# A change to a kernel

A Trainium2 kernel in Tile. Each change is traced through the code before it is run; then its result is given, and at the end why.

## The inputs

From the reference program:

~~~python
D_MODEL = 1024
BATCH = 1
SEQ = 512
DEPTH = 2
CHUNK = 64
Q_BLOCK = 128
ROPE_THETA = 10000.0
EPS = 1e-6
D_FF = 2816
N_BRANCH = 4
MIX_WIDTH = 512
DA_HEADS = 4
DA_QK_DIM = 64
DA_V_DIM = 128
GLA_HEADS = 4
GLA_DK = 64
GLA_DV = 128
GLA_GATE_RANK = 16
GLA_GATE_TAU = 16.0
SSD_HEADS = 8
SSD_HEAD_DIM = 64
SSD_GROUPS = 2
SSD_STATE = 128
SSD_CONV = 4
SSD_INNER = SSD_HEADS * SSD_HEAD_DIM
SSD_CONV_DIM = SSD_INNER + 2 * SSD_GROUPS * SSD_STATE
RW_HEADS = 8
RW_HEAD = 64
RW_DIM = RW_HEADS * RW_HEAD
RW_DECAY_RANK = 64
RW_A_RANK = 64
RW_GATE_RANK = 128
RW_DECAY_SCALE = 0.606531
RW_GN_EPS = 64e-5
DA_SIZES = (DA_HEADS * 2 * DA_QK_DIM, DA_HEADS * 2 * DA_QK_DIM, DA_HEADS * DA_V_DIM)
GLA_SIZES = (GLA_HEADS * GLA_DK, GLA_HEADS * GLA_DK, GLA_HEADS * GLA_DV, GLA_HEADS * GLA_DV, GLA_GATE_RANK)
SSD_SIZES = (SSD_INNER, SSD_CONV_DIM, SSD_HEADS)
RW_SIZES = (RW_DIM, RW_DIM, RW_DIM, RW_DECAY_RANK, RW_A_RANK, RW_GATE_RANK)
GATE_COLS = N_BRANCH * D_MODEL
~~~

The reference program's inputs, by name, type and shape:

~~~text
x: float32 [1, 512, 1024]
ffn1_norm: float32 [2, 1024]
ffn1_wg: float32 [2, 1024, 2816]
ffn1_wu: float32 [2, 1024, 2816]
ffn1_wd: float32 [2, 2816, 1024]
mix_norm: float32 [2, 1024]
w_in: float32 [2, 1024, 10520]
da_lambda_q1: float32 [2, 64]
da_lambda_k1: float32 [2, 64]
da_lambda_q2: float32 [2, 64]
da_lambda_k2: float32 [2, 64]
da_norm: float32 [2, 128]
gla_gate_w2: float32 [2, 16, 256]
gla_gate_b: float32 [2, 256]
gla_norm: float32 [2, 128]
ssd_conv_w: float32 [2, 4, 1024]
ssd_conv_b: float32 [2, 1024]
ssd_dt_bias: float32 [2, 8]
ssd_a_log: float32 [2, 8]
ssd_d: float32 [2, 8]
ssd_norm: float32 [2, 512]
rw_mu: float32 [2, 1792]
rw_w0: float32 [2, 512]
rw_w2: float32 [2, 64, 512]
rw_a0: float32 [2, 512]
rw_a2: float32 [2, 64, 512]
rw_g2: float32 [2, 128, 512]
rw_k_k: float32 [2, 512]
rw_k_a: float32 [2, 512]
rw_r_k: float32 [2, 512]
rw_norm_w: float32 [2, 512]
rw_norm_b: float32 [2, 512]
w_branch: float32 [2, 4, 512, 1024]
gate_b: float32 [2, 4, 1024]
w_out: float32 [2, 1024, 1024]
ffn2_norm: float32 [2, 1024]
ffn2_wg: float32 [2, 1024, 2816]
ffn2_wu: float32 [2, 1024, 2816]
ffn2_wd: float32 [2, 2816, 1024]
final_norm: float32 [1024]
~~~

## The kernel

This version passes the check below. Parts that the changes do not touch are left out, as marked.

~~~python
import math
from contextlib import ExitStack, contextmanager
from functools import partial
import numpy as np
import concourse.bass as bass
import concourse.tile as tile
from concourse import mybir
F32 = mybir.dt.float32
F32R = mybir.dt.float32r
I32 = mybir.dt.int32
AF = mybir.ActivationFunctionType
ALU = mybir.AluOpType
AX = mybir.AxisListType
PSUM = bass.MemoryType.PSUM
DRAM = bass.MemoryType.DRAM
L, S, D, F, NFT = 2, 512, 1024, 2816, 22
EPS = 1e-6
NG, NR = 19, 30
NORM_PRIO = 200
TAIL = 3
SLACK = (1.0, 2.0)
TAGS = (("os", "os", "rs", "rs"), ("oy", "oy", "pb", "pb"))
BANKS = {"pb": 2, "rs": 2, "os": 2, "oy": 2}
GN_EPS = 64e-5
DECAY = 0.606531
NT = 4
NC = 8
DA_Q, DA_K, DA_V = 0, 512, 1024
GLA_Q, GLA_K, GLA_V, GLA_OG, GLA_LR = 1536, 1792, 2048, 2560, 3072
SSD_Z, SSD_XBC, SSD_DT = 3088, 3600, 4624
RW_R, RW_K, RW_V, RW_WA, RW_G = 4632, 5144, 5656, 6168, 6296
GATES = 6424
FEAT = (
# ... lines 34 to 41 left out
FEAT_AT = {n: i for i, (n, _) in enumerate(FEAT)}
TOK = [("dq", DA_Q), ("dk", DA_K), ("dv", DA_V), ("gv", GLA_V), ("og", GLA_OG), ("z", SSD_Z)]
TOK_AT = {n: i for i, (n, _) in enumerate(TOK)}
PRM = {}
# ... lines 46 to 52 left out
NPRM = _n
ROW = {"dt_bias": (0, 8), "a_log": (8, 8), "ssd_d": (16, 8)}
NROW = 24
CST = {}
_n = 0
for _name, _w in (
    ("bones", 128), ("hsel", 2), ("rwmask", 128), ("tri", 64), ("tribd", 128), ("gtbd", 128), ("ones2", 256),
    ("cos", 128), ("sin", 128),
):
    CST[_name] = (_n, _w)
    _n += _w
NCST = _n
class Body:
    def __init__(self, tc, a, layers=L):
        self.tc, self.nc, self.a = tc, tc.nc, a
        self.layers = layers
    def tt(self, out, in0, in1, op, eng=None):
        return (eng or self.nc.vector).tensor_tensor(out=out, in0=in0, in1=in1, op=op)
    def mul(self, out, in0, in1, eng=None):
        return self.tt(out, in0, in1, ALU.mult, eng)
    def add(self, out, in0, in1, eng=None):
        return self.tt(out, in0, in1, ALU.add, eng)
    def sub(self, out, in0, in1, eng=None):
        return self.tt(out, in0, in1, ALU.subtract, eng)
    def ts(self, out, in0, s1, op0, s2=None, op1=None, eng=None):
        kw = {} if op1 is None else {"op1": op1}
        return (eng or self.nc.vector).tensor_scalar(out=out, in0=in0, scalar1=s1, scalar2=s2, op0=op0, **kw)
    def stt(self, out, in0, s, in1, op0, op1):
        return self.nc.vector.scalar_tensor_tensor(out=out, in0=in0, scalar=s, in1=in1, op0=op0, op1=op1)
    def act(self, out, in_, func, **kw):
        return self.nc.scalar.activation(out=out, in_=in_, func=func, **kw)
    def rsqrt(self, y, a, pool, tag):
        nc = self.nc
        shape = list(a.shape)
        t = pool.tile(shape, F32, tag=tag + "t", name=tag + "t")
        nc.vector.tensor_scalar(
            out=t.bitcast(I32), in0=a.bitcast(I32), scalar1=1, scalar2=None, op0=ALU.logical_shift_right
        )
        nc.vector.tensor_scalar(
            out=y.bitcast(I32), in0=t.bitcast(I32), scalar1=-1.0, scalar2=1597463007.0, op0=ALU.mult, op1=ALU.add
        )
        for _ in range(3):
            self.stt(t, y, -0.5, y, ALU.mult, ALU.mult)
            self.mul(t, t, a)
            self.stt(y, t, 1.5, y, ALU.add, ALU.mult)
    def rsqrt_neg_half(self, hm, pool):
        t = pool.tile([128, 1], F32, tag="nrt", bufs=4, name="nrt")
        y = pool.tile([128, 1], F32, tag="nry", bufs=4, name="nry")
        self.ts(t.bitcast(I32), hm.bitcast(I32), 1, ALU.logical_shift_right)
        self.ts(y.bitcast(I32), t.bitcast(I32), -1.0, ALU.mult, 1597463007.0 + 2.0**30 - 2.0**22, ALU.add)
        for _ in range(3):
            self.stt(t, y, hm[:, 0:1], y, ALU.mult, ALU.mult)
            self.stt(y, t, 1.5, y, ALU.add, ALU.mult)
        return y
    def keep(self, t):
        self.nc.gpsimd.memset(t, 1.0)
        self.nc.gpsimd.memset(t[:, 0:512:64], 0.0)
        return t
    @contextmanager
    def prio(self, d):
        self.tc.cur_priority += d
        yield
        self.tc.cur_priority -= d
    def chained(self, last, fn):
        if last is None:
            return fn()
        with self.tc.issue_after(last.ins):
            return fn()
    def unit(self, ap, lo="dve"):
        nc = self.nc
        raw = self.wp.tile([128, 1024], F32, tag="wraw", name="wraw")
        nc.sync.dma_start(out=raw, in_=ap)
        hi = self.wp.tile([128, 1024], F32R, tag="whi", name="whi")
        low = self.wp.tile([128, 1024], F32R, tag="wlo", name="wlo")
        nc.scalar.copy(hi, raw)
        eng = nc.gpsimd if lo == "pool" else nc.vector
        eng.tensor_tensor(out=low, in0=raw, in1=hi.bitcast(F32), op=ALU.subtract)
        return hi, low
    def mm3(self, ps, lh, ll, rh, rl, first, last):
        mm = self.nc.tensor.matmul
        mm(out=ps, lhsT=lh, rhs=rh, start=first, stop=False)
        mm(out=ps, lhsT=lh, rhs=rl, start=False, stop=False)
        return mm(out=ps, lhsT=ll, rhs=rh, start=False, stop=last)
    def feat(self, ap):
        hi, low = self.unit(ap)
        ps = self.small("pb")
        for k in range(8):
            c = slice(k * 128, (k + 1) * 128)
            self.mm3(ps, hi[:, c], low[:, c], self.xh[:, k, :], self.xl[:, k, :], k == 0, k == 7)
        return ps
    def feat2(self, aps):
        ws = [self.unit(ap, "pool") for ap in aps]
        pss = [self.small("pb") for _ in aps]
        last = None
        for h in range(2):
            n = slice(256 * h, 256 * h + 256)
            for (hi, low), ps in zip(ws, pss):
                for k in range(8):
                    c = slice(k * 128, (k + 1) * 128)
                    last = self.chained(last if k == 0 else None, lambda: self.mm3(
                        ps[:, n], hi[:, c], low[:, c], self.xh[:, k, n], self.xl[:, k, n], k == 0, k == 7))
        return pss
    def tok(self, units, lh, ll, tags=("pb", "pb", "oy", "oy"), tail=0):
        mm = self.nc.tensor.matmul
        pst = [self.small(t) for t in tags]
        nk = 2 * len(units)
        def one(t, k, hi, low):
            lt = slice(t * 128, (t + 1) * 128)
            c = slice((k % 2) * 512, (k % 2 + 1) * 512)
            mm(out=pst[t], lhsT=lh(k)[:, lt], rhs=hi[:, c], start=k == 0, stop=False)
            mm(out=pst[t], lhsT=lh(k)[:, lt], rhs=low[:, c], start=False, stop=False)
            mm(out=pst[t], lhsT=ll(k)[:, lt], rhs=hi[:, c], start=False, stop=k == nk - 1)
        n = len(units) - tail
        for u, ap in enumerate(units[:n]):
            w = self.unit(ap)
            for k in (2 * u, 2 * u + 1):
                for t in range(NT):
                    one(t, k, *w)
        ws = [self.unit(ap) for ap in units[n:]]
        for t in range(NT):
            for j, w in enumerate(ws):
                for k in (2 * (n + j), 2 * (n + j) + 1):
                    one(t, k, *w)
        return pst
    def small(self, name, shape=(128, 512)):
        return self.pp.tile(list(shape), F32, tag=name, bufs=BANKS[name], name=name)
    def gain_row(self, gain, pool):
        g = pool.tile([128, 1024], F32, tag="grow", bufs=1, name="grow")
        self.nc.sync.dma_start(out=g, in_=gain.partition_broadcast(128))
        return g
    def norm(self, *args, **kw):
        with self.prio(-NORM_PRIO):
            self.norm_(*args, **kw)
    def norm_(self, x, gain, pool, out=None, g=None):
        nc = self.nc
        if out is None:
            self.xh = self.xp.tile([128, 8, 512], F32R, tag="xh", name="xh")
            self.xl = self.xp.tile([128, 8, 512], F32R, tag="xl", name="xl")
        if g is None:
            g = self.gain_row(gain, pool)
        for t in range(NT):
            hm = [pool.tile([128, 1], F32, tag=f"hm{h}", bufs=4, name="hm") for h in range(2)]
            for h in range(2):
                junk = pool.tile([128, 512], F32, tag="junk", bufs=1, name="junk")
                ss = pool.tile([128, 1], F32, tag=f"ss{h}", bufs=4, name="ss")
                self.act(junk, x[t][h], AF.Square, accum_out=ss)
                self.ts(hm[h], ss, -0.5 / D, ALU.mult, hm[0][:, 0:1] if h else -0.5 * EPS, ALU.add)
            r = self.rsqrt_neg_half(hm[1], pool)
            xn = [pool.tile([128, 512], F32, tag="xn", bufs=6, name="xn") for _ in range(2)]
            for h in range(2):
                self.stt(xn[h], x[t][h], r[:, 0:1], g[:, h * 512 : (h + 1) * 512], ALU.mult, ALU.mult)
                if out is not None:
                    nc.sync.dma_start(out=out[t * 128 : (t + 1) * 128, h * 512 : (h + 1) * 512], in_=xn[h])
                    continue
                ps = self.small("os", (128, 4, 128))
                for k in range(4):
                    nc.tensor.transpose(ps[:, k, :], xn[h][:, k * 128 : (k + 1) * 128], self.ident)
                o = (slice(None), slice(4 * h, 4 * h + 4), slice(t * 128, (t + 1) * 128))
                nc.scalar.copy(self.xh[o], ps)
                self.sub(self.xl[o], ps, self.xh[o].bitcast(F32))
    def store_x(self, x, dst):
        for t in range(NT):
            for h in range(2):
                self.nc.sync.dma_start(
                    out=dst[t * 128 : (t + 1) * 128, h * 512 : (h + 1) * 512], in_=x[t][h]
                )
    def load_x(self, src, pool, tag, tiles=range(NT)):
        x = []
        for t in tiles:
            row = []
            for h in range(2):
                v = pool.tile([128, 512], F32, tag=tag, bufs=8, name="x")
                self.nc.sync.dma_start(out=v, in_=src[t * 128 : (t + 1) * 128, h * 512 : (h + 1) * 512])
                row.append(v)
            x.append(row)
        return x
    def ffn(self, i, xsrc, xdst, gain, out=None):
        nc, tc, a = self.nc, self.tc, self.a
        with tc.tile_pool(name=f"ffn{i}", bufs=1, reuse_waits="tile") as fp:
            hh = fp.tile([128, NFT, 512], F32R, name="hh")
            hl = fp.tile([128, NFT, 512], F32R, name="hl")
            for f in range(NFT):
                if f == 0:
                    psg, psu = self.feat2([a["ffn_gu"][i, f, 0], a["ffn_gu"][i, f, 1]])
                else:
                    psg = self.feat(a["ffn_gu"][i, f, 0])
                    psu = self.feat(a["ffn_gu"][i, f, 1])
                s = fp.tile([128, 512], F32, tag="s", bufs=2, name="s")
                self.act(s, psg, AF.Silu)
                self.mul(s, s, psu)
                nc.scalar.copy(hh[:, f, :], s)
                self.sub(hl[:, f, :], s, hh[:, f, :].bitcast(F32))
            x = self.load_x(xsrc, fp, "x")
            for h in range(2):
                units = [a["ffn_d"][i, h, j] for j in range(11)]
                pst = self.tok(units, lambda k: hh[:, k, :], lambda k: hl[:, k, :], TAGS[h], tail=TAIL * h)
                for t in range(NT):
                    self.stt(x[t][h], pst[t], 0.5, x[t][h], ALU.mult, ALU.add)
            if xdst is not None:
                self.store_x(x, xdst)
            self.norm(x, gain, fp, out)
    def p(self, name, i=0, n=1):
        o = PRM[name][0] + i
        return self.prm[:, o : o + n]
    def c(self, name):
        o, w = CST[name]
        return self.cst[:, o : o + w]
    def row(self, name):
        o, w = ROW[name]
        return self.rows[:, o : o + w]
    def mix(self, l, xsrc, xdst, gain):
        nc, tc, a = self.nc, self.tc, self.a
        self.l = l
        self.wf = lambda n: a["win_f"][l, FEAT_AT[n]]
        self.wt = lambda n: [a["win_t"][l, TOK_AT[n], u] for u in range(4)]
        with tc.tile_pool(name=f"mc{l}", bufs=1, reuse_waits="tile") as cp:
            self.cp = cp
            self.cst = cp.tile([128, NCST], F32, name="cst")
            nc.sync.dma_start(out=self.cst, in_=a["cst"])
            self.prm = cp.tile([128, NPRM], F32, name="prm")
            nc.sync.dma_start(out=self.prm, in_=a["prm"][l])
            self.rows = cp.tile([128, NROW], F32, name="rows")
            nc.sync.dma_start(out=self.rows, in_=a["rows"][l].partition_broadcast(128))
            self.lor = cp.tile([128, 1280], F32, name="lor")
            nc.sync.dma_start(out=self.lor, in_=a["lor"][l])
            self.gtbd, self.bones = (cp.tile([128, 128], F32R, name=n) for n in ("gtbd", "bones"))
            nc.scalar.copy(self.gtbd, self.c("gtbd"))
            nc.scalar.copy(self.bones, self.c("bones"))
            yd = self.dp.tile([4, 128, 4, 512], F32, tag="yd", name="yd")
            gd = self.dp.tile([32, 128, 512], F32, tag="gd", name="gd")
            self.acc, self.done = None, set()
            with ExitStack() as es:
                with tc.tile_pool(name=f"mg{l}", bufs=NG, side="right", reuse_waits="tile") as gp:
                    self.gp = gp
                    self.cotrace([self.first(yd[3]), self.others(yd)], self.filler(yd, gd, es))
                yp = es.enter_context(tc.tile_pool(name=f"my{l}", bufs=1, side="right", reuse_waits="tile"))
                x = self.load_x(xsrc, yp, "x")
                acc = []
                for _ in self.merge(2, self.yc, gd, yp, acc):
                    pass
                for h in range(2):
                    units = [a["wout"][l, h, u] for u in range(4)]
                    pst = self.tok(units, lambda k: acc[k // 4][0][:, k % 4, :], lambda k: acc[k // 4][1][:, k % 4, :],
                                   TAGS[h], tail=TAIL * h)
                    for t in range(NT):
                        self.add(x[t][h], pst[t], x[t][h])
                self.store_x(x, xdst)
                self.norm(x, gain, yp)
    def first(self, ydst):
        with self.tc.tile_pool(name=f"mr{self.l}", bufs=1, reuse_waits="tile") as rp:
            self.rp = rp
            yield from self.rwkv(ydst)
        self.done.add(3)
    def others(self, yd):
        yield from self.diff_attn(yd[0])
        self.done.add(0)
        yield from self.gla(yd[1])
        self.done.add(1)
        yield from self.ssd()
        self.done.add(2)
    def filler(self, yd, gd, es):
        order = (0, 3, 1, 2)
        ys = {}
        def load(m):
            if not ys:
                self.mp = es.enter_context(self.tc.tile_pool(name=f"mm{self.l}", bufs=1, reuse_waits="tile"))
            ys[m] = self.y_split()
            y = self.mp.tile([128, 4, 512], F32, tag="y", name="y")
            self.nc.sync.dma_start(out=y, in_=yd[m])
            self.nc.scalar.copy(ys[m][0], y)
            self.sub(ys[m][1], y, ys[m][0].bitcast(F32))
        for m in order:
            for d in range(8):
                if not ys and {0, 3} <= self.done:
                    load(0)
                self.gate(gd, m * 8 + d)
                yield True
        for n, m in enumerate(order[:3]):
            while not {0, 3, m} <= self.done:
                yield False
            if m not in ys:
                load(m)
            for u, _ in enumerate(self.merge(m, ys[m], gd)):
                nxt = order[n + 1]
                if u == 1 and nxt in self.done and nxt != 2:
                    load(nxt)
                yield True
    def y_split(self):
        return [self.mp.tile([128, 4, 512], F32R, tag=t, bufs=2, name=t) for t in ("yh", "yl")]
    def gate(self, gd, i):
        ps = self.feat(self.wf(f"gate{i}"))
        sg = self.cp.tile([128, 512], F32, tag="sg", bufs=2, name="sg")
        self.act(sg, ps, AF.Sigmoid, bias=self.p("gate_b", i))
        self.nc.sync.dma_start(out=gd[i], in_=sg)
    def cotrace(self, streams, filler):
        pe = 0.0
        ready = [[0.0, i, s] for i, s in enumerate(streams)]
        while ready:
            ready.sort(key=lambda z: z[:2])
            cur = ready[0]
            if cur[0] > pe and next(filler, False):
                pe += 5.2
                continue
            cost = next(cur[2], None)
            if cost is None:
                ready.remove(cur)
                continue
            start = max(cur[0], pe) if cost[0] > 3 else cur[0]
            pe = max(pe, cur[0]) + cost[0]
            cur[0] = start + cost[0] + cost[1] * SLACK[cur[1]]
        for f in filler:
            assert f
    def g2(self, shape=(128, 512), dt=F32, name="g"):
        return self.gp.tile(list(shape), dt, tag="g", name=name)
    def merge(self, m, ys, gd, lp=None, outs=None):
        nc, a, mp = self.nc, self.a, self.mp
        yh, yl = ys
        first = self.acc is None
        if first:
            self.acc = []
        acc = self.acc
        for u in range(4):
            hi, low = self.unit(a["wbr"][self.l, m, u])
            for d2 in range(2):
                d = 2 * u + d2
                sg = mp.tile([128, 512], F32, tag="msg", bufs=6, name="msg")
                nc.sync.dma_start(out=sg, in_=gd[m * 8 + d])
                ps = self.small("pb")
                for k in range(4):
                    c = slice((d2 * 4 + k) * 128, (d2 * 4 + k + 1) * 128)
                    self.mm3(ps, hi[:, c], low[:, c], yh[:, k, :], yl[:, k, :], k == 0, k == 3)
                if first:
                    t = mp.tile([128, 512], F32, tag="acc", bufs=8, name="acc")
# ... lines 386 to 390 left out
                if outs is not None:
                    if d % 4 == 0:
                        outs.append([lp.tile([128, 4, 512], F32R, name=n) for n in ("ah", "al")] if d else self.y_split())
                    nc.scalar.copy(outs[-1][0][:, d % 4, :], acc[d])
                    self.sub(outs[-1][1][:, d % 4, :], acc[d], outs[-1][0][:, d % 4, :].bitcast(F32))
            yield 5.2, 0
    def rwkv(self, ydst):
        nc, a, rp = self.nc, self.a, self.rp
        mm = nc.tensor.matmul
        def r2(shape=(128, 512), name="r"):
            return rp.tile(list(shape), F32, tag="r", bufs=NR, name=name)
        def sm(shape, tag, bufs=2):
            return rp.tile(list(shape), F32, tag=tag, bufs=bufs, name=tag)
        mu = self.p("mu", 0, 14)
        omu = rp.tile([128, 14], F32, name="omu")
        self.ts(omu, mu, -1.0, ALU.mult, 1.0, ALU.add)
        w2 = self.lor[0:64, 0:512]
        a2 = self.lor[64:128, 0:512]
        gw = self.lor[:, 512:1024]
        def shifted(name, i, ps=None):
            if ps is None:
                ps = self.feat(self.wf(name))
            t = r2(name="sh")
            self.act(t, ps, AF.Identity, scale=mu[:, i : i + 1])
            o = r2(name=name)
            self.act(o[:, 0:1], ps[:, 0:1], AF.Identity, scale=omu[:, i : i + 1])
            self.stt(o[:, 1:512], ps[:, 1:512], omu[:, i : i + 1], t[:, 0:511], ALU.mult, ALU.add)
            return o
        pw, pg = self.feat2([self.wf("rwa"), self.wf("rwg")])
        wa = shifted("rwa", 12, pw)
        self.act(wa[0:64, :], wa[0:64, :], AF.Tanh)
        yield 5.2, 0.16
        gl = shifted("rwg", 13, pg)
        self.act(gl, gl, AF.Sigmoid)
        yield 5.2, 0.035
        for ph in range(2):
# ... lines 427 to 430 left out
            nd = self.dp.tile([64, 32, 32], F32, tag="nd", name="nd")
            for pl in range(2):
# ... lines 433 to 496 left out
                qh, ql = (rp.tile([128, 512], F32R, tag="r", bufs=NR, name=n) for n in ("qh", "ql"))
# ... lines 498 to 594 left out
            xd = self.dp.tile([96, 32, 32], F32, tag="xdi", name="xdi")
# ... lines 596 to 632 left out
            def flip(yc, t):
                ts_ = slice(t * 128, (t + 1) * 128)
                pt = self.small("rs", (128, 2, 2, 64))
                for pl in range(2):
                    for j2 in range(2):
                        for h in range(2):
                            hp = slice(64 * h, 64 * h + 64)
                            mm(out=pt[hp, pl, j2, :], lhsT=yc[hp, j2, pl, :], rhs=self.ident[hp, hp], start=True, stop=True)
                    if t == 0:
                        yo[pl] = r2(name="yo")
                    self.stt(yo[pl][:, ts_], pt[:, pl].rearrange("p j t -> p (j t)"), self.p("nw", 2 * ph + pl),
                             bv[pl][:, ts_], ALU.mult, ALU.add)
# ... lines 645 to 716 left out
    def diff_attn(self, ydst):
        nc = self.nc
        mm = nc.tensor.matmul
# ... lines 720 to 726 left out
        ls = dp.tile([128, 2], F32, name="ls")
        nc.vector.tensor_reduce(out=ls, in_=lt, axis=AX.X, op=ALU.add)
        self.act(ls, ls, AF.Exp)
        nlam = dp.tile([128, 1], F32, name="nlam")
        self.sub(nlam, ls[:, 1:2], ls[:, 0:1])
        self.ts(nlam, nlam, -lam_init, ALU.add)
        gda = dp.tile([128, 1], F32, name="gda")
# ... lines 734 to 778 left out
        for qb in range(NT):
            n = (qb + 1) * 128
            o = self.g2((128, 4, 128), name="dao")
            for h in range(4):
                pr, l2 = [], dp.tile([128, 2], F32, tag="l2", bufs=2, name="l2")
# ... lines 784 to 787 left out
                for c, s in enumerate(sc):
                    nc.vector.memset(s[0:64, n - 64 : n], -3.0e38)
                    mx = dp.tile([128, 1], F32, tag="mx", bufs=4, name="mx")
# ... lines 791 to 794 left out
                r2 = dp.tile([128, 2], F32, tag="r2", bufs=2, name="r2")
# ... lines 796 to 813 left out
            ss = dp.tile([128, 4], F32, tag="das", bufs=2, name="das")
            nc.vector.tensor_reduce(out=ss, in_=sq, axis=AX.X, op=ALU.add)
            self.ts(ss, ss, 1.0 / 128, ALU.mult, EPS, ALU.add)
            rs = dp.tile([128, 4], F32, tag="dar", bufs=2, name="dar")
# ... lines 818 to 825 left out
    def softplus_neg_abs(self, x, e, u):
        self.act(e, x, AF.Exp, scale=-1.0)
        self.act(x, e, AF.Ln, bias=1.0)
        self.ts(u, e, 1.0, ALU.add)
        self.stt(u, u, 1.0, e, ALU.subtract, ALU.subtract)
        self.act(e, x, AF.Exp, scale=-1.0)
        self.mul(u, u, e)
        self.sub(x, x, u)
    def gla(self, ydst):
        nc, cp = self.nc, self.cp
        mm = nc.tensor.matmul
# ... lines 837 to 843 left out
        dx = cp.tile([128, 4, 8], F32, name="dx")
        self.add(dx, pd, self.row("dt_bias").unsqueeze(1).to_broadcast([128, 4, 8]))
        dm = cp.tile([128, 4, 8], F32, name="dm")
        self.ts(dm, dx, 0.0, ALU.max)
        de = cp.tile([128, 4, 8], F32, name="de")
        du = cp.tile([128, 4, 8], F32, name="du")
# ... lines 850 to 856 left out
        for p in range(2):
# ... lines 858 to 860 left out
            self.act(ax, px, AF.Abs, bias=self.p("gla_b", p))
            self.ts(mn, px, self.p("gla_b", p), ALU.add, 0.0, ALU.min)
            self.softplus_neg_abs(ax, e, u)
            self.sub(mn, mn, ax)
            g = ax
            nc.vector.tensor_tensor_scan(out=g, data0=self.keep(u), data1=mn, initial=0.0, op0=ALU.mult, op1=ALU.add)
            g3 = g.rearrange("p (c t) -> p c t", c=NC)
            yield 0.9, 2.92
            d = cp.tile([128, NC], F32, tag=f"gdec{p}", name="gdec")
            self.act(d, g3[:, :, 63], AF.Exp, scale=1.0 / 16)
            dec.append(d)
            self.sub(
                u.rearrange("p (c t) -> p c t", c=NC), g3, g3[:, :, 32:33].to_broadcast([128, NC, 64])
            )
            self.act(e, u, AF.Exp, scale=1.0 / 16)
            self.act(u, u, AF.Exp, scale=-1.0 / 16)
            pq = self.feat(self.wf(f"gq{p}"))
            self.stt(e, pq, 0.125, e, ALU.mult, ALU.mult)
            self.act(mn, g, AF.Exp, scale=1.0 / 16)
            pk = self.feat(self.wf(f"gk{p}"))
            self.mul(u, u, pk)
            k2 = self.g2(name="k2")
            self.sub(
                k2.rearrange("p (c t) -> p c t", c=NC), g3[:, :, 63:64].to_broadcast([128, NC, 64]), g3
            )
# ... lines 886 to 888 left out
            pt = self.small("os", (128, 4, 128))
            for t in range(NT):
                nc.tensor.transpose(pt[:, t, :], k2[:, t * 128 : (t + 1) * 128], self.ident)
            kdt = g.rearrange("p (c f) -> p c f", c=NC)
            pa = self.small("os", (128, 8, 64))
# ... lines 894 to 901 left out
            for h in range(2):
                hp, vp = slice(64 * h, 64 * h + 64), slice(64 - 64 * h, 128 - 64 * h)
                w = self.g2((128, 8, 64), name="lq")
                self.stt(w[hp], pq[hp].rearrange("p (c t) -> p c t", c=NC), 0.125,
                         mn[hp].rearrange("p (c t) -> p c t", c=NC), ALU.mult, ALU.mult)
                self.mul(w[vp], pa[vp], self.c("tri")[vp].unsqueeze(1).to_broadcast([64, 8, 64]))
                lq.append(w)
            yield 1.5, 2.8
        pv = self.tok(self.wt("gv"), *xs)
        rv = [self.g2((128, 4, 128), name="rv") for _ in range(NC)]
        for h in range(2):
            hp, vp = slice(64 * h, 64 * h + 64), slice(64 - 64 * h, 128 - 64 * h)
            nc.gpsimd.memset(rv[0][hp, h::2, :], 0.0)
            for c in range(NC):
                nc.scalar.copy(
# ... lines 917 to 921 left out
        og = []
        for t in range(NT):
            s = self.g2(name="og")
            self.act(s, po[t], AF.Sigmoid)
# ... lines 926 to 928 left out
        for t in range(NT):
            n = 2 if t < NT - 1 else 1
            pk = self.small("os", (128, 2, 2, 128))
            for j in range(n):
# ... lines 933 to 937 left out
            for j in range(n):
                c = 2 * t + j
                for q in range(4):
                    p, h = q // 2, q % 2
                    hp = slice(64 * h, 64 * h + 64)
                    if c == 0:
                        nc.vector.tensor_copy(rv[1][hp, q, :], pk[hp, j, p, :])
                    else:
                        self.stt(rv[c + 1][hp, q, :], rv[c][hp, q, :], dec[p][hp, c : c + 1], pk[hp, j, p, :], ALU.mult, ALU.add)
            psy = self.small("oy", (128, 4, 128))
            for q in range(4):
                for j in range(2):
# ... lines 950 to 954 left out
            ss = cp.tile([128, 4], F32, tag="gs", bufs=2, name="gs")
            nc.vector.tensor_reduce(out=ss, in_=sq, axis=AX.X, op=ALU.add)
            self.ts(ss, ss, 1.0 / 128, ALU.mult, EPS, ALU.add)
            rs = cp.tile([128, 4], F32, tag="gr", bufs=2, name="gr")
            self.rsqrt(rs, ss, cp, "gl")
            self.mul(sq, y3, rs.unsqueeze(2).to_broadcast([128, 4, 128]))
            s = og[t]
            self.mul(s, s, sq.rearrange("p h v -> p (h v)"))
            pt = self.small("os", (128, 4, 128))
            for h in range(4):
                nc.tensor.transpose(pt[:, h, :], s[:, h * 128 : (h + 1) * 128], self.ident)
            self.act(sq, pt, AF.Identity, scale=self.p("gla_n"))
            nc.sync.dma_start(out=ydst[:, :, t * 128 : (t + 1) * 128], in_=sq)
            yield 1.4, 3.5
    def ssd(self):
        nc, cp = self.nc, self.cp
        mm = nc.tensor.matmul
        xs_ = (lambda k: self.xh[:, k, :], lambda k: self.xl[:, k, :])
        dt = self.dt
        na = cp.tile([128, 8], F32, name="na")
        self.act(na, self.row("a_log"), AF.Exp)
        da = cp.tile([128, 4, 8], F32, name="da")
        self.stt(da.rearrange("p t h -> p t h"), dt, -1.0, na.unsqueeze(1).to_broadcast([128, 4, 8]), ALU.mult, ALU.mult)
        das = [cp.tile([128, 4, 8], F32R, name=n) for n in ("dah", "dal")]
        nc.scalar.copy(das[0], da)
        self.sub(das[1], da, das[0].bitcast(F32))
        pe = self.small("os", (128, 128))
        for t in range(NT):
            mm(out=pe[:, t * 8 : t * 8 + 8], lhsT=self.c("tribd"), rhs=da[:, t, :], start=True, stop=True)
            mm(out=pe[:, 32 + t * 8 : 40 + t * 8], lhsT=self.c("gtbd"), rhs=da[:, t, :], start=True, stop=True)
# ... lines 985 to 988 left out
        ex = cp.tile([128, 128], F32, name="ex")
# ... lines 990 to 995 left out
        for i in range(8):
            ps = self.feat(self.wf(f"xbc{i}"))
            o = self.g2(name="conv")
            w = lambda k: self.p("conv_w", k * 8 + i)
            self.act(o, ps, AF.Identity, scale=w(3), bias=self.p("conv_b", i))
            for k in range(3):
                s = 3 - k
                self.stt(o[:, s:512], ps[:, 0 : 512 - s], w(k), o[:, s:512], ALU.mult, ALU.add)
            sg = self.g2(name="csg")
            self.act(sg, o, AF.Sigmoid)
            self.mul(o, o, sg, nc.gpsimd)
            f.append(o)
            yield 5.2, 0
        xf, bf, cf = f[0:4], f[4:6], f[6:8]
        psc = self.small("os", (128, 4, 2, 64))
        for t in range(NT):
            for g in range(2):
                for j in range(2):
# ... lines 1014 to 1016 left out
        self.mul(
            sc.rearrange("p t g i -> p (t g) i"), psc.rearrange("p t g i -> p (t g) i"),
            self.c("tri").unsqueeze(1).to_broadcast([128, 8, 64]),
        )
        yield 1, 1.47
        pz = self.tok(self.wt("z"), *xs_)
        szs = []
        for t in range(NT):
            sz = self.g2(name="sz")
            self.act(sz, pz[t], AF.Sigmoid)
# ... lines 1027 to 1030 left out
        for t in range(NT):
            ts_ = slice(t * 128, (t + 1) * 128)
            px = self.small("os", (128, 4, 128))
            for k in range(4):
                nc.tensor.transpose(px[:, k, :], xf[k][:, ts_], self.ident)
            p8 = px.rearrange("p k f -> p (k f)").rearrange("p (h f) -> p h f", h=8)
            xc = self.g2((128, 8, 64), name="xc")
            self.mul(xc, p8, dt[:, t, :].unsqueeze(2).to_broadcast([128, 8, 64]))
            xd = self.g2((128, 8, 64), name="xd")
            self.mul(xd, p8, self.row("ssd_d").unsqueeze(2).to_broadcast([128, 8, 64]))
            pb = self.small("os", (128, 2, 128))
            for g in range(2):
                nc.tensor.transpose(pb[:, g, :], bf[g][:, ts_], self.ident)
            bt = self.g2((128, 2, 128), name="bt")
            nc.scalar.copy(bt, pb)
            pl = self.small("os", (128, 512))
            for j in range(2):
                rr = self.g2((128, 8, 64), F32R, name="rr")
                self.mul(
                    rr, das[j][:, t, :].unsqueeze(2).to_broadcast([128, 8, 64]),
                    self.c("tri").unsqueeze(1).to_broadcast([128, 8, 64]), nc.vector if j else nc.gpsimd,
                )
                mm(out=pl, lhsT=self.gtbd, rhs=rr.rearrange("p h i -> p (h i)"), start=j == 0, stop=j == 1)
            xe = self.g2((128, 8, 64), name="xe")
            lm = self.g2((128, 8, 64), name="lm")
            self.act(lm.rearrange("p h i -> p (h i)"), pl, AF.Exp)
            self.mul(xe, xc, de[:, t, :].unsqueeze(2).to_broadcast([128, 8, 64]))
            lm4 = lm.rearrange("p (g h) i -> p g h i", g=2)
            self.mul(lm4, lm4, sc[:, t].unsqueeze(2).to_broadcast([128, 2, 4, 64]))
            yield 1.8, 4.13
            yi = xd
            py1 = self.small("oy", (128, 8, 64))
            for h in range(8):
                for j in range(2):
                    b = slice(64 * j, 64 * j + 64)
                    mm(out=py1[b, h, :], lhsT=lm[b, h, :], rhs=xc[b, h, :], start=True, stop=True)
            self.add(yi, py1, xd)
            phs = [self.small("oy", (128, 8, 64)) for _ in range(2 if t < NT - 1 else 1)]
            for g in range(2):
                for j, ph in enumerate(phs):
# ... lines 1071 to 1074 left out
            for j, ph in enumerate(phs):
                c = 2 * t + j
                new = self.g2((128, 8, 64), name="hs")
                if c == 0:
                    nc.scalar.copy(new, ph)
                else:
                    self.mul(new, state, dc[:, c, :].unsqueeze(2).to_broadcast([128, 8, 64]), nc.gpsimd)
                    self.add(new, new, ph)
                state = new
                states.append(new)
            py2 = self.small("os", (128, 8, 64))
            for g in range(2):
                for j in range(2):
                    if states[j] is not None:
                        cs = slice((2 * t + j) * 64, (2 * t + j) * 64 + 64)
                        mm(out=py2[64 * j : 64 * j + 64, 4 * g : 4 * g + 4, :].rearrange("p h f -> p (h f)"), lhsT=cf[g][:, cs],
                           rhs=states[j][:, 4 * g : 4 * g + 4, :].rearrange("p h f -> p (h f)"), start=True, stop=True)
            lo = 64 if t == 0 else 0
            t2 = lm
            self.mul(t2[lo:], py2[lo:], ea[lo:, t, :].unsqueeze(2).to_broadcast([128 - lo, 8, 64]))
            self.add(yi[lo:], yi[lo:], t2[lo:])
            yield 4, 3
            yf = yi.rearrange("p h f -> p (h f)")
            sz = szs[t]
            self.mul(yf, yf, sz)
            ss = cp.tile([128, 2], F32, tag="ssn", bufs=2, name="ssn")
            for g in range(2):
                self.act(sz[:, g * 256 : g * 256 + 256], yf[:, g * 256 : g * 256 + 256], AF.Square, accum_out=ss[:, g : g + 1])
            self.ts(ss, ss, 1.0 / 256, ALU.mult, EPS, ALU.add)
            rs = cp.tile([128, 2], F32, tag="ssr", bufs=2, name="ssr")
            self.rsqrt(rs, ss, cp, "sd")
            for g in range(2):
                self.ts(yf[:, g * 256 : g * 256 + 256], yf[:, g * 256 : g * 256 + 256], rs[:, g : g + 1], ALU.mult)
            pt = self.small("os", (128, 4, 128))
            for k in range(4):
                nc.tensor.transpose(pt[:, k, :], yf[:, k * 128 : (k + 1) * 128], self.ident)
            s3 = sz.rearrange("p (k f) -> p k f", k=4)
            self.mul(s3, pt, self.p("ssd_n", 0, 4).unsqueeze(2).to_broadcast([128, 4, 128]))
            if t == 0:
                self.yc = self.y_split()
            o = (slice(None), slice(None), slice(t * 128, (t + 1) * 128))
            nc.scalar.copy(self.yc[0][o], s3)
            self.sub(self.yc[1][o], s3, self.yc[0][o].bitcast(F32))
            yield 0.4, 1.28
    def run(self):
        nc, tc, a = self.nc, self.tc, self.a
        with ExitStack() as es:
            ep = lambda **k: es.enter_context(tc.tile_pool(**k))
            kp = ep(name="const", bufs=1)
            self.wp = ep(name="w", bufs=3)
            self.xp = ep(name="xt", bufs=1)
            self.pp = ep(name="psum", bufs=1, space=PSUM)
            self.dp = ep(name="dram", bufs=2, space=DRAM)
            self.ident = kp.tile([128, 128], F32, name="ident")
            with tc.tile_pool(name="x0", bufs=1, reuse_waits="tile") as p0:
                x = self.load_x(a["x"], p0, "x", range(0, 1))
                g = self.gain_row(a["nrm"][0], p0)
                nc.sync.dma_start(out=self.ident, in_=a["ident"])
                x += self.load_x(a["x"], p0, "x", range(1, NT))
                self.norm(x, None, p0, g=g)
            src = a["x"]
            for l in range(self.layers):
                xa = self.dp.tile([512, 1024], F32, tag="xd", name="xa")
                self.ffn(2 * l, src, xa, a["nrm"][3 * l + 1])
                xb = self.dp.tile([512, 1024], F32, tag="xd", name="xb")
                self.mix(l, xa, xb, a["nrm"][3 * l + 2])
                if l < L - 1:
                    xc = self.dp.tile([512, 1024], F32, tag="xd", name="xc")
                    self.ffn(2 * l + 1, xb, xc, a["nrm"][3 * l + 3])
                    src = xc
                else:
                    self.ffn(2 * l + 1, xb, None, a["nrm"][6], a["out"])
def constants():
    f = np.float32
    c = np.zeros((128, NCST), f)
    def put(name, v):
        o, w = CST[name]
        c[:, o : o + w] = np.asarray(v, f).reshape(128, w)
    i = np.arange(128)
    same = (i[:, None] // 64) == (i[None, :] // 64)
    put("bones", same)
    put("hsel", (i[:, None] // 64) == np.arange(2)[None, :])
    m = np.zeros((128, 128))
    j, t = i[:, None] % 64, np.arange(64)[None, :]
    m[:, :64] = t > j
    m[:, 64:] = t >= j
    put("rwmask", m)
    put("tri", t >= j)
    put("tribd", same & (i[:, None] <= i[None, :]))
    put("gtbd", same & (i[:, None] > i[None, :]))
    o2 = np.zeros((128, 2, 128))
    o2[:64, 0] = 1
    o2[64:, 1] = 1
    put("ones2", o2)
    inv = (f(10000.0) ** (-np.arange(32, dtype=f) / f(32))).astype(f)
    ang = (np.arange(S, dtype=f)[:, None] * inv[None, :]).astype(f)
    put("cos", np.cos(ang).reshape(4, 128, 32).transpose(1, 0, 2))
    put("sin", np.sin(ang).reshape(4, 128, 32).transpose(1, 0, 2))
    return c
def layout(inp):
    g = {k: np.asarray(v) for k, v in inp.items()}
    f = np.float32
    r = {"x": np.ascontiguousarray(g["x"][0]), "ident": np.eye(128, dtype=f), "cst": constants()}
    def cols(w):
        n = w.shape[1] // 128
        return w.reshape(8, 128, n, 128).transpose(2, 1, 0, 3).reshape(n, 128, 1024)
    def rows(w):
        nk, n = w.shape[0] // 128, w.shape[1] // 512
        return w.reshape(nk // 2, 2, 128, n, 512).transpose(3, 0, 2, 1, 4).reshape(n, nk // 2, 128, 1024)
    gu, dn, wf, wt, wb, wo, nrm, prm, row, lam, lor = ([] for _ in range(11))
    for l in range(L):
        for k in (1, 2):
# ... lines 1187 to 1191 left out
        misc[:, 32:40] = w[:, SSD_DT : SSD_DT + 8]
        wf.append(np.concatenate([cols(misc if o is None else w[:, o : o + 128]) for _, o in FEAT]))
        wt.append(np.concatenate([rows(w[:, o : o + 512]) for _, o in TOK]))
        b = g["w_branch"][l].reshape(4, 4, 128, 4, 2, 128).transpose(0, 3, 2, 4, 1, 5)
        wb.append(b.reshape(4, 4, 128, 1024))
        wo.append(rows(g["w_out"][l]))
        nrm += [g["ffn1_norm"][l], g["mix_norm"][l], g["ffn2_norm"][l]]
        pm = np.zeros((128, NPRM), f)
        def put(name, v):
            o, n = PRM[name]
            pm[:, o : o + n] = np.asarray(v).reshape(n, 128).T
# ... lines 1203 to 1210 left out
        prm.append(pm)
        row.append(np.concatenate([g["ssd_dt_bias"][l], g["ssd_a_log"][l], g["ssd_d"][l]]))
        lam.append(np.concatenate([g[f"da_lambda_{n}"][l] for n in ("q1", "k1", "q2", "k2")]))
        lo = np.zeros((128, 1280), f)
        lo[0:64, 0:512] = g["rw_w2"][l]
        lo[64:128, 0:512] = g["rw_a2"][l]
        lo[:, 512:1024] = g["rw_g2"][l]
        lo[0:16, 1024:1280] = g["gla_gate_w2"][l]
        lor.append(lo)
    nrm.append(g["final_norm"])
    for name, v in (("ffn_gu", gu), ("ffn_d", dn), ("win_f", wf), ("win_t", wt), ("wbr", wb), ("wout", wo),
                    ("nrm", nrm), ("prm", prm), ("rows", row), ("lam", lam), ("lor", lor)):
        r[name] = np.ascontiguousarray(np.stack(v))
    r["win_t"] = r["win_t"].reshape(L, len(TOK), 4, 128, 1024)
    return r
def kernel(**inputs):
# ... lines 1227 to 1229 left out
    nc = bacc.Bacc("TRN2", target_bir_lowering=False, num_devices=1)
    aps, feeds = {}, {}
    for name, v in arrays.items():
        feeds[f"in_{name}"] = v
        aps[name] = nc.dram_tensor(f"in_{name}", v.shape, mybir.dt.from_np(v.dtype), kind="ExternalInput").ap()
    aps["out"] = nc.dram_tensor("out", (S, D), F32, kind="ExternalOutput").ap()
    with tile.TileContext(nc) as tc:
        Body(tc, aps).run()
    res = run_bass_kernel_spmd(nc, [feeds], core_ids=[0])
    return np.asarray(res.results[0]["out"]).reshape(1, S, D)
~~~

## The check

Each version is built for the chip and then run in the instruction-level simulator with its race detector on. The run must end, and the outputs must be finite and agree with the reference within bounds. A version can fail by a data race, a semaphore race, a deadlock, NaN or inf, wrong values, a read of memory that it has not written, or a refusal by the build. The simulator fills memory that was never written with NaN and refuses most reads of bytes that still belong to an earlier tile. Tile gives a tile its slot at its first write; tiles of one tag take their slots in the order in which the code first writes them, while other ready work may be reordered; a deadlock over slots is found when the kernel is built. The race detector takes semaphore waits and drains, with what follows from them, as order. Queue order serves between TensorE's matmuls and transposes, except in the row-tile case below; on another engine it does not order a compute instruction's write after an earlier compute instruction's read, whatever the distance. It also counts as data races, when nothing orders them, two engines on one PSUM bank and 32-partition quadrant, reads included; two matmuls from different row tiles of one tiling mode into one bank and quadrant; and two Pool instructions in which different Q7 cores both read or both write the same 16 partitions, the cores being counted from each operand's start partition. A wait on an engine's compute instruction covers its earlier compute instructions. Most reads of SBUF or PSUM bytes last written under another tensor's name are refused, padding included.

## Change 1, to the kernel above

~~~diff
--- before.py
+++ after.py
@@ -98,11 +98,9 @@
     def rsqrt_neg_half(self, hm, pool):
         t = pool.tile([128, 1], F32, tag="nrt", bufs=4, name="nrt")
         y = pool.tile([128, 1], F32, tag="nry", bufs=4, name="nry")
-        self.ts(t.bitcast(I32), hm.bitcast(I32), 1, ALU.logical_shift_right)
-        self.ts(y.bitcast(I32), t.bitcast(I32), -1.0, ALU.mult, 1597463007.0 + 2.0**30 - 2.0**22, ALU.add)
-        for _ in range(3):
-            self.stt(t, y, hm[:, 0:1], y, ALU.mult, ALU.mult)
-            self.stt(y, t, 1.5, y, ALU.add, ALU.mult)
+        self.ts(y, hm, -2.0, ALU.mult, -0.5, ALU.mult)
+        self.stt(t, y, hm[:, 0:1], y, ALU.mult, ALU.mult)
+        self.stt(y, t, 1.5, y, ALU.add, ALU.mult)
         return y
     def keep(self, t):
         self.nc.gpsimd.memset(t, 1.0)
@@ -118,15 +116,17 @@
             return fn()
         with self.tc.issue_after(last.ins):
             return fn()
-    def unit(self, ap, lo="dve"):
+    def raw(self, ap):
+        raw = self.wp.tile([128, 1024], F32, tag="wraw", name="wraw")
+        self.nc.sync.dma_start(out=raw, in_=ap)
+        return raw
+    def unit(self, ap):
         nc = self.nc
-        raw = self.wp.tile([128, 1024], F32, tag="wraw", name="wraw")
-        nc.sync.dma_start(out=raw, in_=ap)
+        raw = self.early.pop(0) if self.early else self.raw(ap)
         hi = self.wp.tile([128, 1024], F32R, tag="whi", name="whi")
         low = self.wp.tile([128, 1024], F32R, tag="wlo", name="wlo")
         nc.scalar.copy(hi, raw)
-        eng = nc.gpsimd if lo == "pool" else nc.vector
-        eng.tensor_tensor(out=low, in0=raw, in1=hi.bitcast(F32), op=ALU.subtract)
+        self.sub(low, raw, hi.bitcast(F32))
         return hi, low
     def mm3(self, ps, lh, ll, rh, rl, first, last):
         mm = self.nc.tensor.matmul
@@ -141,16 +141,25 @@
             self.mm3(ps, hi[:, c], low[:, c], self.xh[:, k, :], self.xl[:, k, :], k == 0, k == 7)
         return ps
     def feat2(self, aps):
-        ws = [self.unit(ap, "pool") for ap in aps]
+        mm = self.nc.tensor.matmul
+        ws = [self.unit(ap) for ap in aps]
         pss = [self.small("pb") for _ in aps]
         last = None
-        for h in range(2):
-            n = slice(256 * h, 256 * h + 256)
+        n = slice(0, 256)
+        for low_part in range(2):
             for (hi, low), ps in zip(ws, pss):
                 for k in range(8):
                     c = slice(k * 128, (k + 1) * 128)
-                    last = self.chained(last if k == 0 else None, lambda: self.mm3(
-                        ps[:, n], hi[:, c], low[:, c], self.xh[:, k, n], self.xl[:, k, n], k == 0, k == 7))
+                    for w, x in ((low, self.xh),) if low_part else ((hi, self.xh), (hi, self.xl)):
+                        first, end = not low_part and k == 0 and x is self.xh, low_part == 1 and k == 7
+                        last = self.chained(last if k == 0 else None, lambda: mm(
+                            out=ps[:, n], lhsT=w[:, c], rhs=x[:, k, n], start=first, stop=end))
+        n = slice(256, 512)
+        for (hi, low), ps in zip(ws, pss):
+            for k in range(8):
+                c = slice(k * 128, (k + 1) * 128)
+                last = self.chained(last if k == 0 else None, lambda: self.mm3(
+                    ps[:, n], hi[:, c], low[:, c], self.xh[:, k, n], self.xl[:, k, n], k == 0, k == 7))
         return pss
     def tok(self, units, lh, ll, tags=("pb", "pb", "oy", "oy"), tail=0):
         mm = self.nc.tensor.matmul
@@ -1126,12 +1135,25 @@
             self.pp = ep(name="psum", bufs=1, space=PSUM)
             self.dp = ep(name="dram", bufs=2, space=DRAM)
             self.ident = kp.tile([128, 128], F32, name="ident")
+            self.early = []
             with tc.tile_pool(name="x0", bufs=1, reuse_waits="tile") as p0:
+                row = p0.tile([1, 1024], F32, name="row")
+                nc.sync.dma_start(out=row, in_=a["nrm"][0].unsqueeze(0))
                 x = self.load_x(a["x"], p0, "x", range(0, 1))
-                g = self.gain_row(a["nrm"][0], p0)
                 nc.sync.dma_start(out=self.ident, in_=a["ident"])
-                x += self.load_x(a["x"], p0, "x", range(1, NT))
+                x += self.load_x(a["x"], p0, "x", range(1, 2))
+                early = [self.raw(a["ffn_gu"][0, 0, 0])]
+                x += self.load_x(a["x"], p0, "x", range(2, NT))
+                one = p0.tile([1, 128], F32, name="one")
+                nc.vector.memset(one, 1.0)
+                g = p0.tile([128, 1024], F32, name="g")
+                for h in range(2):
+                    hs = slice(512 * h, 512 * h + 512)
+                    pg = self.small("oy")
+                    nc.tensor.matmul(out=pg, lhsT=one, rhs=row[:, hs], start=True, stop=True)
+                    nc.vector.tensor_copy(g[:, hs], pg)
                 self.norm(x, None, p0, g=g)
+            self.early = early
             src = a["x"]
             for l in range(self.layers):
                 xa = self.dp.tile([512, 1024], F32, tag="xd", name="xa")
~~~

### Trace

1. The diff by hunk.
 - `rsqrt_neg_half`: the shift and magic-number seed with three Newton rounds becomes one `ts` seed and one round. Tags `nrt` and `nry`, [128,1], 4 slots each.
 - `unit`: the load is split out as `raw`, a pre-loaded tile may come from `self.early`, and the `lo` argument goes, so every `low` is made on VectorE. Tags `wraw`, `whi`, `wlo`.
 - `feat2`: columns 0:256 now run all `hi` products for both banks, then the `low` products. Columns 256:512 run as `mm3` groups. Tag `pb`, two banks.
 - `run`: `row` [1,1024], `one` [1,128] and `g` [128,1024] in pool x0. The gain is broadcast by two K=1 matmuls into `oy`. One `wraw` load is issued early.

2. What does `rsqrt_neg_half` receive? In `norm_`, `self.ts(hm[h], ss, -0.5 / D, ALU.mult, hm[0][:, 0:1] if h else -0.5 * EPS, ALU.add)` makes hm[0] = -0.5*ss0/D - 0.5*EPS, and hm[1] adds the second half. So `hm` = -a/2, where a = mean square + EPS. The caller then multiplies x by r[:,0:1] and the gain, so r must approximate a^(-1/2).

3. What does the new seed compute? The helper is `def ts(self, out, in0, s1, op0, s2=None, op1=None, eng=None)`. The call `self.ts(y, hm, -2.0, ALU.mult, -0.5, ALU.mult)` therefore gives y = (hm * -2.0) * -0.5. The first product is a. The second operation is a multiply, not a power, so y = -a/2 = hm. That is not an estimate of a^(-1/2), and it is negative.

4. Does the single round repair it? `self.stt(t, y, hm[:, 0:1], y, ALU.mult, ALU.mult)` gives t = y*hm*y = hm^3. `self.stt(y, t, 1.5, y, ALU.add, ALU.mult)` gives (hm^3 + 1.5)*hm. With a = 1: hm = -0.5, t = -0.125, y = 1.375 * -0.5 = -0.6875, where 1 is wanted. With a = 0.25: hm = -0.125, y is about -0.187, where 2 is wanted. With a = 4: hm = -2, t = -8, y = -6.5 * -2 = 13, where 0.5 is wanted. Newton from a negative start heads for the negative root, and one round reaches neither. The factor is right only where (hm^3 + 1.5)*hm = a^(-1/2) by accident, which needs hm^3 below -1.5, a single point near a = 2.5. Rows would not all sit there.

5. Could the error cancel downstream? `norm_` is used for the first norm, in both `ffn` calls and in `mix`, and the last `ffn` passes `a["nrm"][6]` with `out=a["out"]`. That last call stores `xn[h]`, which is x times this factor times the gain, straight to the output. Nothing follows it. A wrong factor there is therefore visible directly, whatever the earlier layers produce.

6. Could it overflow first? The factor grows as about a^4/16 for large a. The printed exponentials take max-subtracted scores or softplus-bounded gates in part; some of those lines are left out. With a of order one the factor is of order one. A finite wrong result is the likelier form, with inf a small remainder.

7. Are the new seed's operands and dependencies sound? `y` is written before the first `stt` reads it, and `t` is written by that `stt` before it is read. Both scalars are immediates. All three tiles are [128,1] in SBUF from partition 0, and Tile puts semaphores on them. Dropping the bitcasts leaves plain fp32.

8. Does `unit` pick the right pre-loaded tile? `self.early = []` comes before pool x0. `early = [self.raw(a["ffn_gu"][0, 0, 0])]` takes wraw slot 1 of 3. `self.early = early` follows the norm, and no `unit` runs between. The first `unit` afterwards is the first of `feat2` in `ffn(0,…)`, for `a["ffn_gu"][i, f, 0]` with i = 0 and f = 0: the same matrix. The list is then empty and every later call loads its own. No printed caller still passes `lo`, so the lost argument breaks nothing shown.

9. Do the `feat2` groups interfere? Bank A columns 0:256: `first` is true only for low_part 0, k = 0, x = xh; 15 more hi matmuls add to it. Bank B does the same in its own bank. The low pass then adds 8 to each, stop at k = 7, for 24 products, as three times eight requires. In between, no start touches the same bank. Only after both are finished does `mm3` on 256:512 set start, clearing the bank's bits but, as the Trainium skill's PSUM page says, not its data. The lambda runs at once in `chained`, so `w`, `x`, `first` and `end` are current. This part holds.

10. Is the K=1 broadcast legal? lhsT is `one` [1,128], rhs is `row[:, hs]` [1,512], and the output is [128,512] fp32, one full bank. Each is fp32 from partition 0. `row` is filled by a DMA of 1024 values, `one` by memset, `g` by two copies from PSUM on VectorE. The two `oy` slots serve h = 0 and 1. `norm` receives `g=g`, so `gain=None` is never used. The product 1.0 * gain gives the gain in every row.

11. Space and slots: x0 swaps a 4 KiB `grow` for a 4 KiB `g`, plus 4 KiB and 512 bytes per partition for `row` and `one`, in a pool that ends before the larger ffn pool opens. The early `wraw` waits on no earlier tile. No cycle follows from the printed lines.

12. Weighing. Groups, slots and operands close. The seed does not: it is certain on every schedule, raises no build error, and the factor at a near 1 has the wrong sign and size, carried to the stored output. The forecast is finite wrong values, with overflow a distant second.

Verdict before the run: it gives wrong values (chance of passing: 2 in 100).

### Result

The version produced NaN or inf.

~~~text
NonfiniteError: dt.float32@yc_4895_set:[[256, 128], [1, 256]]_acted has 32768 nonfinite elements, 100%
~~~

## Trying a fix

Steps 3 and 4 found this fault; step 6 underrated overflow. The message's 128 by 256 elements, all 32768 nonfinite, fit the `yc` that `flip` reads in `rwkv`, likely fed by the mis-scaled norm through left-out lines. The seed's second operation must be a power.

~~~diff
--- before.py
+++ after.py
@@ -99,5 +99,5 @@
         t = pool.tile([128, 1], F32, tag="nrt", bufs=4, name="nrt")
         y = pool.tile([128, 1], F32, tag="nry", bufs=4, name="nry")
-        self.ts(y, hm, -2.0, ALU.mult, -0.5, ALU.mult)
+        self.ts(y, hm, -2.0, ALU.mult, -0.5, ALU.pow)
         self.stt(t, y, hm[:, 0:1], y, ALU.mult, ALU.mult)
         self.stt(y, t, 1.5, y, ALU.add, ALU.mult)
~~~

With `hm` = -a/2, the seed becomes a to the power -0.5, and the one round then gives t = -0.5 and y times 1.0, refining a root already close. EPS keeps a positive, so the power stays finite. No tile, slot or instruction is added. The remaining risks are that no printed line uses `ALU.pow`, so the build might refuse it, and a second fault hidden in the left-out lines; both look small. Chance of passing: 90 in 100.

The patched version was refused by the build.

~~~text
DOES NOT COMPILE: (TensorScalarPtr: I-117)Source Kernel "kernel:"File "kernel.py",line 79 [INTERNAL_ERROR] [NCC_IXCG864] ISA check failed
 6# 0x00005640C3A5E59B in bin/walrus_driver
[cut]
~~~

### A second try, on top of the first

The first try named the right fault, the seed, but its patch fell short: the version no longer reaches the simulator. The message, cut after the stack, names instruction I-117, a TensorScalarPtr, at `kernel.py` line 79 with "ISA check failed". Line 79, counted from the top, is the return in `ts`. The same call with `ALU.mult` in both places built, and only the second operation became `ALU.pow`, so that pair is what the check refuses on VectorE. The repair can supply a close positive estimate of the inverse root without a power. The Trainium skill's ScalarE page lists `Sqrt`, with scale applied first, and sends reciprocals to VectorE. `Sqrt` of -2.0 times `hm`, then a reciprocal, keeps the short seed and single round that the change wanted.

~~~diff
--- before.py
+++ after.py
@@ -99,5 +99,6 @@
         t = pool.tile([128, 1], F32, tag="nrt", bufs=4, name="nrt")
         y = pool.tile([128, 1], F32, tag="nry", bufs=4, name="nry")
-        self.ts(y, hm, -2.0, ALU.mult, -0.5, ALU.pow)
+        self.act(t, hm, AF.Sqrt, scale=-2.0)
+        self.nc.vector.reciprocal(y, t)
         self.stt(t, y, hm[:, 0:1], y, ALU.mult, ALU.mult)
         self.stt(y, t, 1.5, y, ALU.add, ALU.mult)
~~~

`t` becomes the root of a and `y` its inverse, so the round, with t near -0.5, squares a small relative error away; EPS keeps a positive. The tile `t` is rewritten only after the reciprocal has read it, which Tile orders. No tile is added. New risks are one more activation function against the limit of eight table sets, and a fault still hidden behind the seed. Both seem small, since the printed functions leave room. Chance of passing: 88 in 100.

The patched version passed the check.

The run confirms that a close positive seed with the single round is enough; the version was not run on a chip. The patch cures the fault and keeps the other hunks. It gives up a seed made on VectorE alone: ScalarE now takes a `Sqrt` first, and VectorE waits for it. The refusal shows that multiply followed by `ALU.pow` fails there, not whether `ALU.pow` fails in every pair. The first try's "must be a power" was too strict: a root followed by a reciprocal serves. The first try's path to `yc` rests on left-out lines. `rsqrt` keeps its own seed and three rounds, so it needs no mending.

## Why change 1 failed

A single Newton round can be relied on only from an estimate that is already near the positive root, and a seed formed by two multiplications by constants is linear in its input. Before the change, the bit-shift seed was positive and close, and three rounds refined it. A second rule came from the build: an operation that the helper accepts must still pass the ISA check. The wrong factor is arithmetic, so a chip would compute it too, though nonfinite output there is not run.

The trace in hindsight. Steps 3 to 5 found the real line. Step 6 chose the wrong failure: "With a of order one the factor is of order one. A finite wrong result is the likelier form, with inf a small remainder." It assumed that a stays near one at every norm, though an unnormalised residual feeds the next. Step 12 and the verdict repeat that forecast.

The printed code showed the danger: `self.mul(s, s, psu)` is about quadratic in the wrong scale once the gate is large and positive, `self.stt(x[t][h], pst[t], 0.5, x[t][h], ALU.mult, ALU.add)` puts the product into x, and the factor then grows with the fourth power of a. Step 6 named that power and did not carry it through a second norm. Its comfort about the exponentials was also too wide: in `gla`, `self.act(u, u, AF.Exp, scale=-1.0 / 16)` takes the negative of a difference of summed log gates, which nothing printed bounds once the input is unnormalised. The size of the weights is not printed, so nonfinite was not provable, but finite deserved less confidence.

Step 4 is also too broad: "Newton from a negative start heads for the negative root" contradicts its own 13 at a = 4. A round keeps a negative y negative only where a*y^2 is below 3, which for y = -a/2 means a below about 2.3. Steps 8 to 11 closed other hunks, and the patched version, which passed, keeps those lines.

To carry over. When a normalisation's reciprocal root gets a new seed or fewer rounds, evaluate it at several input sizes, then carry the error through the residual into the next norm before choosing between wrong values and overflow.
